# Stick-breaking attention: keep factors held in the PSUM score banks, scanned from PSUM into SBUF, with bank-release waits moved to the scan

A Trainium2 kernel in raw Bass, reviewed for correctness before it was run.

## The reference

~~~python
import jax, jax.numpy as jnp
from jax import lax
import numpy as np
D_MODEL = 1024
BATCH = 1
SEQ = 1024
DEPTH = 2
CHUNK = 64
Q_BLOCK = 2 * CHUNK
N_MIXERS = 2
CONV_WIDTH = 3
MIX_WIDTH = D_MODEL
SB_HEADS = 16
SB_HEAD_DIM = MIX_WIDTH // SB_HEADS
N_MEM = 256
MEM_HEADS = 4
MEM_HEAD_DIM = 128
MEM_WIDTH = MEM_HEADS * MEM_HEAD_DIM
IN_WIDTH = 3 * MIX_WIDTH + MEM_WIDTH
OUT_WIDTH = MIX_WIDTH + MEM_WIDTH
D_FF = -(-(8 * D_MODEL) // (3 * 256)) * 256
N_CONV_LAYERS = (DEPTH + N_MIXERS - 1) // N_MIXERS
EPS = 1e-6
kernel_name = "hybrid_shortconv_stickbreaking_memxattn"
def rmsnorm(x, g):
    xf = x.astype(jnp.float32)
    y = xf * lax.rsqrt(jnp.mean(xf * xf, axis=-1, keepdims=True) + EPS)
    return (y * g.astype(jnp.float32)).astype(x.dtype)
def short_conv_mixer(b_gate, c_gate, u, w_conv):
    y = c_gate * u
    y = lax.conv_general_dilated(
        y, w_conv[:, None, :].astype(y.dtype),
        window_strides=(1,),
        padding=[(CONV_WIDTH - 1, 0)],
        dimension_numbers=("NWC", "WIO", "NWC"),
        feature_group_count=y.shape[-1])
    return b_gate * y
def stick_breaking_attention(q, k, v):
    b, h, s, dh = q.shape
    n_blk = s // Q_BLOCK
    scale = dh ** -0.5
    kf = k.astype(jnp.float32)
    vf = v.astype(jnp.float32)
    q_blocks = q.astype(jnp.float32).reshape(b, h, n_blk, Q_BLOCK, dh).transpose(2, 0, 1, 3, 4)
    key_pos = jnp.arange(s)
    def block(args):
        qb, t0 = args
        t = t0 + jnp.arange(Q_BLOCK)
        mask = key_pos[None, :] < t[:, None]
        z = jnp.einsum("bhqd,bhkd->bhqk", qb, kf) * scale
        log_keep = jnp.where(mask, jax.nn.log_sigmoid(-z), 0.0)
        later = lax.cumsum(log_keep, axis=3, reverse=True) - log_keep
        log_a = jax.nn.log_sigmoid(z) + later
        a = jnp.where(mask, jnp.exp(log_a), 0.0)
        return jnp.einsum("bhqk,bhkd->bhqd", a, vf)
    out = lax.map(block, (q_blocks, jnp.arange(n_blk) * Q_BLOCK))
    return out.transpose(1, 2, 0, 3, 4).reshape(b, h, s, dh).astype(q.dtype)
def memory_cross_attention(q, mem_kv, g_q, g_k):
    b, s, _ = q.shape
    m = mem_kv.shape[1]
    k, v = jnp.split(mem_kv, 2, axis=-1)
    qh = rmsnorm(q.reshape(b, s, MEM_HEADS, MEM_HEAD_DIM), g_q)
    kh = rmsnorm(k.reshape(b, m, MEM_HEADS, MEM_HEAD_DIM), g_k)
    vh = v.reshape(b, m, MEM_HEADS, MEM_HEAD_DIM)
    scores = jnp.einsum("bshd,bmhd->bhsm", qh, kh).astype(jnp.float32) * (MEM_HEAD_DIM ** -0.5)
    p = jax.nn.softmax(scores, axis=-1).astype(vh.dtype)
    o = jnp.einsum("bhsm,bmhd->bshd", p, vh)
    return o.reshape(b, s, MEM_WIDTH)
def setup_inputs(seed: int = 0) -> dict:
    key = jax.random.key(seed)
    ks = jax.random.split(key, 13)
    f32 = jnp.float32
    x = jax.random.normal(ks[0], (BATCH, SEQ, D_MODEL), f32)
    mem = jax.random.normal(ks[1], (BATCH, N_MEM, D_MODEL), f32)
    w_in = jax.random.normal(ks[2], (DEPTH, D_MODEL, IN_WIDTH), f32) * D_MODEL ** -0.5
    w_out = jax.random.normal(ks[3], (DEPTH, OUT_WIDTH, D_MODEL), f32) * OUT_WIDTH ** -0.5
    w_mem_kv = jax.random.normal(ks[4], (DEPTH, D_MODEL, 2 * MEM_WIDTH), f32) * D_MODEL ** -0.5
    w_conv = jax.random.normal(ks[5], (N_CONV_LAYERS, CONV_WIDTH, MIX_WIDTH), f32) * CONV_WIDTH ** -0.5
    w_ffn_in = jax.random.normal(ks[6], (DEPTH, D_MODEL, 2 * D_FF), f32) * D_MODEL ** -0.5
    w_ffn_out = jax.random.normal(ks[7], (DEPTH, D_FF, D_MODEL), f32) * D_FF ** -0.5
    g_mix = 1.0 + 0.02 * jax.random.normal(ks[8], (DEPTH, D_MODEL), f32)
    g_mem = 1.0 + 0.02 * jax.random.normal(ks[9], (DEPTH, D_MODEL), f32)
    g_ffn = 1.0 + 0.02 * jax.random.normal(ks[10], (DEPTH, D_MODEL), f32)
    g_q = 1.0 + 0.02 * jax.random.normal(ks[11], (DEPTH, MEM_HEAD_DIM), f32)
    g_k = 1.0 + 0.02 * jax.random.normal(ks[12], (DEPTH, MEM_HEAD_DIM), f32)
    return {"x": x, "mem": mem, "w_in": w_in, "w_out": w_out, "w_mem_kv": w_mem_kv,
            "w_conv": w_conv, "w_ffn_in": w_ffn_in, "w_ffn_out": w_ffn_out,
            "g_mix": g_mix, "g_mem": g_mem, "g_ffn": g_ffn, "g_q": g_q, "g_k": g_k}
def reference(x, mem, w_in, w_out, w_mem_kv, w_conv, w_ffn_in, w_ffn_out,
              g_mix, g_mem, g_ffn, g_q, g_k):
    b, s, _ = x.shape
    for i in range(DEPTH):
        h = rmsnorm(x, g_mix[i])
        proj = h @ w_in[i]
        p0, p1, p2 = jnp.split(proj[..., :3 * MIX_WIDTH], 3, axis=-1)
        q_mem = proj[..., 3 * MIX_WIDTH:]
        if i % N_MIXERS == 0:
            mixed = short_conv_mixer(p0, p1, p2, w_conv[i // N_MIXERS])
        else:
            def heads(t):
                return t.reshape(b, s, SB_HEADS, SB_HEAD_DIM).transpose(0, 2, 1, 3)
            o = stick_breaking_attention(heads(p0), heads(p1), heads(p2))
            mixed = o.transpose(0, 2, 1, 3).reshape(b, s, MIX_WIDTH)
        mem_kv = rmsnorm(mem, g_mem[i]) @ w_mem_kv[i]
        mem_out = memory_cross_attention(q_mem, mem_kv, g_q[i], g_k[i])
        x = x + jnp.concatenate([mixed, mem_out], axis=-1) @ w_out[i]
        h = rmsnorm(x, g_ffn[i])
        gate, up = jnp.split(h @ w_ffn_in[i], 2, axis=-1)
        x = x + (jax.nn.silu(gate) * up) @ w_ffn_out[i]
    return x
_drawn_inputs = setup_inputs
def setup_inputs(seed=0):
    import zlib
    import numpy as np
    out = dict(_drawn_inputs(seed))
    spreads = {}
    factors = {'g_mem': 8.0, 'g_ffn': 3.366, 'g_q': 8.0, 'g_k': 8.0}
    for name, (base, spread) in spreads.items():
        noise = np.random.default_rng([zlib.crc32(name.encode()), seed]).standard_normal(out[name].shape)
        drawn = base * np.exp(spread * noise) if base else spread * noise
        out[name] = __import__('jax').numpy.asarray(drawn.astype(out[name].dtype))
    for name, factor in factors.items():
        out[name] = (out[name] * factor).astype(out[name].dtype)
    return out
~~~

## The kernel before

This version passed the check below.

Parts that the change does not touch are left out, as marked.

~~~python
from contextlib import ExitStack
import numpy as np
import concourse.bass as bass
from concourse import mybir
F32 = mybir.dt.float32
F32R = mybir.dt.float32r
ALU = mybir.AluOpType
ACT = mybir.ActivationFunctionType
AX_X = mybir.AxisListType.X
P = 128
SEQ, DM, LAYERS = 1024, 1024, 2
KB = DM // P
HALF = 512
NMEM, MHEADS = 256, 4
SHEAD = 64
FF = 2816
FBLK = FF // P
PAIRS = FBLK - 3
PRODUCTS = 7
PARTS = ((0, 4, 4), (8, 12, 4), (16, 19, 3))
DOWN_PAIRS = len(PARTS) * KB // 2
ALL = PAIRS + DOWN_PAIRS
DOWN_ORDER = (0, 3, 2, 1, 0, 1, 2, 3, 0, 1, 2, 3)
TURNS = (ALL - 2) // 2
HALVES = 2 * PRODUCTS
ADDS = PRODUCTS * DOWN_PAIRS
EPS = 1e-6
UCOLS = KB * P
WSLOTS = 3
A_UNITS = 2 * MHEADS
B_UNITS = MHEADS
C_UNITS = 3 * KB
C_LEAD = 4
CONV = (("cu", 1), ("b", 1), ("cu", 2), ("cu", 3), ("b", 3), ("cu", 4), ("cu", 5), ("b", 5), ("cu", 6), ("cu", 7))
CONV_PAIRS = len(CONV)
E_UNITS = 3 * (KB // 2)
FILLED = 12
LEAD = 3
F_UNITS = 2 * LEAD
LAYER_UNITS = B_UNITS + C_UNITS + E_UNITS + F_UNITS
UNITS = LAYERS * (A_UNITS + LAYER_UNITS) - (LAYERS + 1) // 2 * (C_UNITS - C_LEAD)
# ... lines 42 to 79 left out
def trunk(nc, xT, memT, wpack, vectors, out):
# ... lines 81 to 97 left out
    PAIR_SLABS = KB * UNITS
    CONV_SLABS = PAIR_SLABS + 2 * KB * ALL * LAYERS
    def slabs(first, n):
        return wpack[bass.ds(first, n)].rearrange("a d -> (a d)").rearrange("(q d) -> q d", q=P)
    with ExitStack() as ctx:
        arena_bytes = (nc.sbuf_usable_end - nc.sbuf_base) // 32 * 32 - 32
        arena = ctx.enter_context(nc.sbuf_tensor("arena", [P, arena_bytes // 4], F32))
# ... lines 105 to 113 left out
        def sem(name):
            return ctx.enter_context(nc.semaphore(name))
# ... lines 116 to 124 left out
        R = place("R", [P, SEQ], F32)
# ... lines 126 to 147 left out
        Z = cursor[0]
# ... lines 149 to 172 left out
        ME = Z + 48 * K1 + 32
# ... lines 174 to 179 left out
        OFF = Z + 16 * K1 + 32
# ... lines 181 to 198 left out
        ROW = (SEQ - P, SEQ)
# ... lines 200 to 224 left out
        XH, XL = 32 * K1, 64 * K1
        TILE_AT = [(Z, Z + 8 * K1), (Z + 16 * K1, Z + 24 * K1), (Z + 32 * K1, Z + 40 * K1)] + \
# ... lines 227 to 244 left out
        ps = ctx.enter_context(nc.psum_tensor("ps", [P, 8, HALF], F32))
        def banks(b, n=2):
            return ps[:, b:b + n, :].rearrange("p a c -> p (a c)")
        d_kv = nc.dram_tensor("d_kv", (LAYERS, 4, P, MHEADS * NMEM), F32R, kind="Internal").ap()
        d_me = nc.dram_tensor("d_me", (P, MHEADS, SEQ), F32, kind="Internal").ap()
        d_mix = nc.dram_tensor("d_mix", (KB - 1, P, SEQ), F32, kind="Internal").ap()
        d_tile = nc.dram_tensor("d_tile", (len(PARTS), PRODUCTS, P, 4, HALF), F32, kind="Internal").ap()
        d_split = nc.dram_tensor("d_split", (len(PARTS), 3, 2, P, 4, HALF), F32, kind="Internal").ap()
        d_a21 = nc.dram_tensor("d_a21", (LEAD, P, HALF), F32, kind="Internal").ap()
        d_x = nc.dram_tensor("d_x", (P, KB, SEQ), F32, kind="Internal").ap()
# ... lines 255 to 385 left out
        GATED = LEAD + 2 * PAIRS
        SECONDS = [blk for k0, k1, kn in PARTS for blk in range(k1, k1 + kn)]
        SLOT = (0, 2, 3, 1)
# ... lines 389 to 409 left out
        SPLIT_AT = ((3, 6), (0, 3, 6), (0, 3, 6))
        CONVERTED = [[n for n in range(HALVES) if n // 2 not in SPLIT_AT[ch]] for ch in range(len(PARTS))]
        CONVERTED_BEFORE = [sum(map(len, CONVERTED[:ch])) for ch in range(len(PARTS) + 1)]
        HALF_AT = (((), (0,), (1,), (2,), (3,), (4,), (5,), (), (8,), (9,), (10, 11), (), (), ()),) + \
# ... lines 414 to 423 left out
        AB = sum(map(ab_count, range(PAIRS)))
# ... lines 425 to 458 left out
        CHUNKS_BEFORE = [sum(j % 4 + 1 for j in range(it)) for it in range(9)]
        ITEMS, ROWS, CHUNKS = 8, 16, CHUNKS_BEFORE[8]
        FILL = [(4, 4), (2, 2, 1), (3, 1, 1, 1), (0, 2, 1, 1, 1), (4, 4), (2, 2, 1), (3, 1, 1, 1), (1, 4, 0, 0, 0)]
        PIECE_BANK = (3, 7, 1, 3, 7, 1)
        assert sum(map(sum, FILL)) == 6 * KB
        FILL_LAST = [(0, 0), (0, 0, 0), (0, 0, 2, 2), (3, 2, 2, 1, 1), (6, 5), (3, 2, 1), (3, 2, 2, 1), (3, 2, 2, 2, 1)]
        MEM_BANK = (7, 3, 1, 7, 3, 1, 7, 7, 7, 7, 3, 1)
        assert sum(map(sum, FILL_LAST)) == MHEADS * FILLED
        ENDS_LAST = {}
# ... lines 468 to 475 left out
        ENDS = {}
# ... lines 477 to 486 left out
        BATCHES = 4 * MHEADS
# ... lines 488 to 687 left out
        def _(pool):
# ... lines 689 to 719 left out
            for i in range(LAYERS):
# ... lines 721 to 779 left out
                if i % 2 == 1:
# ... lines 781 to 787 left out
                    for par in range(2):
                        for r in range(2):
                            pool.memset(sig[par][r][:, ROW[r] - 1:ROW[r]], 0.0).then_inc(edges_made, 1)
                    def weigh(row, par, r, t):
                        n = key_count(r, t)
                        pool.wait_ge(scanned, row + 1)
                        pool.wait_ge(sig_ready, row + 1)
                        a = sig[par][r][:, ROW[r] - n:ROW[r] - 1]
                        pool.tensor_tensor(a, a, keep[par][r][:, 1:n], ALU.mult).then_inc(a_ready, 1)
                    def pair(hp, last):
                        for it in range(ITEMS):
# ... lines 799 to 859 left out
        def _(act):
# ... lines 861 to 889 left out
            def norm_spread(nu):
                act.wait_ge(spread, nu + 1)
                act.activation(R[:], banks(4 if nu % 2 else 2), ACT.Copy).then_inc(r_ready, 1)
            prep(0)
            act.wait_ge(consts_in, 48)
# ... lines 895 to 906 left out
            for m in range(KB):
                act.activation(mg_hi[1][:, m, :], mem[:, m, :], ACT.Copy, scale=gain[:, 1, 1, m:m + 1]
                               ).then_inc(mg_hi_ready, 1)
            act.wait_ge(mr_ready, 2)
# ... lines 911 to 913 left out
            for i in range(LAYERS):
# ... lines 915 to 926 left out
                for g in range(2):
# ... lines 928 to 937 left out
                    for mb in range(2):
                        act.activation(va_hi[:, mb, g * 2 * P:(g + 1) * 2 * P], ps[:, value_bank(i, g) + mb, 0:2 * P],
                                       ACT.Copy, scale=mcol[:, mb:mb + 1]).then_inc(va_hi_ready, 1)
                act.wait_ge(kstat_full, i + 1)
                act.activation(root[:], ps[:, value_bank(i, 0), 0:KB], ACT.Sqrt, bias=eps[:, 0:1]
                               ).then_inc(kroot_ready, 1)
            for i in range(LAYERS):
# ... lines 945 to 971 left out
                def exps(n):
# ... lines 973 to 976 left out
                    for j in range(2):
                        tb = 2 * (n % 4) + j
                        act.activation(prob[:, b, j, :], ps[:, 4 + b, j * NMEM:(j + 1) * NMEM], ACT.Exp,
                                       bias=nbias[:, b, j:j + 1], scale=rq[:, h % 2, tb:tb + 1],
                                       accum_out=psums[:, b, j:j + 1]).then_inc(exp_done, 1)
                if i == 0:
                    act.wait_ge(xg_lo_ready, 2 * KB)
                    for m in range(KB):
                        act.activation(x[:, m, :], x[:, m, :], ACT.Copy, scale=gain[:, 0, 0, m:m + 1]
                                       ).then_inc(x_scaled, 1)
                    act.wait_ge(kv_stored, 64 * LAYERS)
# ... lines 988 to 1071 left out
                                mixed_hi(m, 1)
                        product(6)
                        act.activation(m0[:, ln[1]], ps[:, xb, :], ACT.Copy).then_inc(c_copied, 1)
                        then(p, 6)
                    prep(u0 + 2)
                    prep(u0 + 3)
                    act.wait_ge(csum_step, 16)
                    for q in (1, 2, 4):
                        sum_hi(q)
                    for q in range(6):
                        granule(q, 0)
                    act.wait_ge(w_used, ue)
                    sum_hi(5)
                    granule(6, 0)
                    for p in range(CONV_PAIRS):
                        conv_pair(p)
                else:
                    def sigmoids(row, par, r, t):
                        n = key_count(r, t)
                        act.wait_ge(z_full, row + 1)
                        z = banks(2 * r)[:, 0:n]
                        act.activation(keep[par][r][:, 0:n], z, ACT.Sigmoid, scale=-1.0).then_inc(keep_ready, 1)
                        act.activation(sig[par][r][:, ROW[r] - n:ROW[r] - 1], z[:, 0:n - 1], ACT.Sigmoid).then_inc(sig_ready, 1)
                    def project(hp, to, piece, b=7):
                        if piece < 4:
                            act.wait_ge(evacuated, hp * 6 + (v0 + piece + 1))
                            half = ln[piece % 2]
                            for other in range(1 + piece // 2):
                                for hh in range(2):
                                    slot, rows, twin = head_place(hh, to)
                                    dst = (sq, sk)[piece // 2]
                                    act.activation(dst[twin if other else rows, slot, half], tf[rows, half], ACT.Copy
                                                   ).then_inc(sqk_hi_ready, 1)
                        if piece >= 6:
                            act.wait_ge(vT_full, hp * 2 + (piece - 5))
                            dst = sv[:, to, 4 * (piece - 6):4 * (piece - 5), :, 0:SHEAD]
                            act.activation(dst, ps[:, b, :].rearrange("p (b h c) -> p b h c", b=4, h=2), ACT.Copy
                                           ).then_inc(vT_hi_ready, 1)
                    def chunk(hp, it, c, first):
                        n, w = CHUNKS_BEFORE[it] + c, chunk_cols(it % 4, c)
                        act.wait_ge(aT_full, hp * CHUNKS + (n + 1))
                        if not (first and n < 2):
                            act.wait_ge(pv_done, hp * CHUNKS + (n - 1))
                        act.activation(aT_hi[:, n % 2].rearrange("p a c -> p (a c)")[:, 0:w], ps[:, 4 + n % 2, 0:w],
                                       ACT.Copy).then_inc(aT_hi_ready, 1)
                    def pair(hp, par, last, first=False):
                        for it in range(ITEMS):
                            t, hh = it % 4, it // 4
                            def ahead(j):
                                item, r = row_ahead(it, j)
                                if not (last and item >= ITEMS):
                                    sigmoids(hp * ROWS + (2 * item + r), item % 2, r, item % 4)
                            late = last and it == ITEMS // 2
                            for c in range(min(t + 1, 2)):
# ... lines 1126 to 1339 left out
        def _(dve):
# ... lines 1341 to 1347 left out
            def split(nu, m, h):
                i, g = nu // 2, 2 * (nu % 2)
                dve.wait_ge(xg_hi_ready, split_count(nu, m, h))
                dve.scalar_tensor_tensor(xg_lo[:, m, ln[h]], x[:, m, ln[h]], gain[:, g, i, m:m + 1],
                                         fp(xg_hi[:, m, ln[h]]), ALU.mult, ALU.subtract).then_inc(xg_lo_ready, 1)
            def reciprocals(ready, done):
                dve.wait_ge(ready[0], ready[1])
# ... lines 1355 to 1357 left out
            def scaled(dst, b, h):
                dve.tensor_tensor(dst, ps[:, b, :], R[:, ln[h]], ALU.mult).then_inc(evacuated, 1)
            dve.memset(eps[:], EPS).then_inc(eps_ready, 1)
            dve.wait_ge(consts_in, 48)
            def memory_lo(i):
                for m in range(KB):
                    dve.wait_ge(mg_hi_ready, KB * i + m + 1)
                    dve.scalar_tensor_tensor(mg_lo[i][:, m, :], mem[:, m, :], gain[:, 1, i, m:m + 1],
                                             fp(mg_hi[i][:, m, :]), ALU.mult, ALU.subtract).then_inc(mg_lo_ready, 1)
            prep(0)
            memory_lo(0)
            prep(1)
            dve.scalar_tensor_tensor(g_qk[:], g_heads[:, 0, :], float(P) ** -0.5, g_heads[:, 1, :],
                                     ALU.mult, ALU.mult).then_inc(gqk_ready, 1)
            prep(2)
            dve.wait_ge(mroot_ready, 2)
# ... lines 1374 to 1388 left out
            for i in range(LAYERS):
# ... lines 1390 to 1406 left out
                for g in range(2):
# ... lines 1408 to 1412 left out
                    for mb in range(2):
                        dve.wait_ge(va_hi_ready, MHEADS * i + 2 * g + mb + 1)
                        cols = slice(g * 2 * P, (g + 1) * 2 * P)
                        dve.scalar_tensor_tensor(
                            va_lo[:, mb, cols], ps[:, value_bank(i, g) + mb, 0:2 * P], mcol[:, mb:mb + 1],
                            fp(va_hi[:, mb, cols]), ALU.mult, ALU.subtract).then_inc(evacuated, 1)
                reciprocals((kroot_ready, i + 1), i + 1)
            for i in range(LAYERS):
# ... lines 1421 to 1430 left out
                def query_root(h):
                    hd = MHEADS * i + h
                    dve.wait_ge(qstat_full, hd + 1)
                    if hd > 0:
                        dve.wait_ge(rq_ready, hd)
                    dve.tensor_tensor(rq_v[:], ps[:, 3, 0:KB], eps_r2[:], ALU.add).then_inc(rqv_ready, 1)
                    dve.wait_ge(rqs_ready, hd + 1)
                    y, s0 = rq[:, h % 2, :], 4 * hd
                    dve.reciprocal(y, rq_s[:]).then_inc(rq_step, 1)
                    dve.wait_ge(rq_step, s0 + 1)
                    dve.tensor_tensor(rq_t[:], rq_v[:], y, ALU.mult).then_inc(rq_step, 1)
                    dve.wait_ge(rq_step, s0 + 2)
                    dve.tensor_tensor(rq_t[:], rq_t[:], y, ALU.mult).then_inc(rq_step, 1)
                    dve.wait_ge(rq_step, s0 + 3)
                    dve.tensor_scalar(rq_t[:], rq_t[:], -0.5, 1.5, ALU.mult, ALU.add).then_inc(rq_step, 1)
                    dve.wait_ge(rq_step, s0 + 4)
                    dve.tensor_tensor(y, y, rq_t[:], ALU.mult).then_inc(rq_ready, 1)
                    dve.wait_ge(rq_ready, hd + 1)
                def maxima(n):
# ... lines 1450 to 1459 left out
                    dve.scalar_tensor_tensor(nbias[:, b, :], smax[:, b, :], -1.0, rq[:, h % 2, tb:tb + 2],
                                             ALU.mult, ALU.mult).then_inc(nbias_ready, 1)
                def normalize(n):
                    b, g = n % 2, BATCHES * i + n
# ... lines 1464 to 1468 left out
                    dve.tensor_tensor(prob[:, b], prob[:, b], rsums[:, b, :].unsqueeze(2).to_broadcast([P, 2, NMEM]),
                                      ALU.mult).then_inc(prob_ready, 1)
                for h in range(2):
                    for half in range(2):
                        query_half(h, half)
                dve.wait_ge(root_ready, 2 * i + 1)
                dve.tensor_scalar(eps_r2[:], ps[:, 5, 0:KB], EPS, EPS, ALU.add, ALU.mult).then_inc(eps_ready, 1)
                dve.wait_ge(eps_ready, i + 2)
                norm(2 * i)
# ... lines 1478 to 1507 left out
                if i % 2 == 0:
# ... lines 1509 to 1530 left out
                    def product_cu(b):
                        dve.wait_ge(conv_step, steps[0])
                        dve.tensor_tensor(cy[:, 2:], cu[:], cc[:], ALU.mult).then_inc(cy_made, 1)
                        dve.wait_ge(cy_made, b + 1)
                        for factor in {0: (), KB - 1: (R, R)}.get(b, (R2,)):
                            own_step()
                            dve.tensor_tensor(cy[:, 2:], cy[:, 2:], factor[:], ALU.mult).then_inc(conv_step, 1)
                    def convolve(b):
                        gate_of = {0: cb, KB - 1: cb7}.get(b, cb if b % 2 else cb2)
                        if b > 0:
                            dve.wait_ge(mix_stored, 16 * b)
                        own_step()
                        dve.tensor_scalar(mixbuf[:], cy[:, 2:], taps[:, 2, b:b + 1], None, ALU.mult).then_inc(conv_step, 1)
                        for j in (1, 0):
                            own_step()
                            dve.scalar_tensor_tensor(mixbuf[:], cy[:, j:j + SEQ], taps[:, j, b:b + 1], mixbuf[:],
                                                     ALU.mult, ALU.add).then_inc(conv_step, 1)
                        if b in (0, KB - 1):
                            dve.wait_ge(conv_step, steps[0])
                        else:
                            own_step()
                            dve.tensor_tensor(mixbuf[:], mixbuf[:], R[:], ALU.mult).then_inc(conv_step, 1)
                            dve.wait_ge(conv_step, steps[0])
                        dve.tensor_tensor(mixbuf[:], mixbuf[:], gate_of[:], ALU.mult).then_inc(conv_done, 1)
                    def after_pair(p):
                        if p < 0:
# ... lines 1557 to 1564 left out
                    def conv_pair(p):
                        xb, yb, zb = conv_banks(p)
                        m0, m1 = conv_dst(p)
                        def add(q, dst, b, source):
                            dve.wait_ge(product_done, PRODUCTS * p + q + 1)
                            dve.wait_ge(c_copied, 4 * p + source)
                            dve.tensor_tensor(dst, dst, ps[:, b, :], ALU.add).then_inc(c_added, 1)
                        after_pair(p - 1)
                        for q in range(3):
                            then(p, q)
                        add(3, m0[:, ln[0]], yb, 1)
                        then(p, 3)
                        if p == CONV_PAIRS - 1:
                            for n in range(4):
                                mixed_lo(n)
                            prep(ue)
                        add(4, m1[:, ln[1]], xb, 2)
                        then(p, 4)
                        if p == CONV_PAIRS - 1:
                            for n in range(4, 6):
                                mixed_lo(n)
                        add(5, m1[:, ln[0]], zb, 3)
                        then(p, 5)
                        then(p, 6)
# ... lines 1589 to 1596 left out
                    own_step()
                    dve.tensor_tensor(R2[:], R[:], R[:], ALU.mult).then_inc(conv_step, 1)
                    for n, q in enumerate((1, 2, 4)):
                        sum_lo(n + 1, q)
                    lead_out(1)
                    for q in range(3):
                        granule(q, 0)
                    lead_out(2)
                    for q in range(3, 6):
                        granule(q, 0)
                    dve.wait_ge(evacuated, v0 + 6)
                    product_cu(0)
                    convolve(0)
                    lead_out(3)
                    sum_lo(4, 5)
                    granule(6, 0)
                    for p in range(CONV_PAIRS):
                        conv_pair(p)
                else:
                    def scan(row, par, r, t, ones=fence):
                        n, width = key_count(r, t), ones.shape[1]
                        dve.wait_ge(keep_ready, row + 1)
                        k = keep[par][r][:, 0:n][:, ::-1]
                        dve.tensor_tensor_scan(k, k, ones[:, width - n:width][:, ::-1], 0.0, ALU.mult, ALU.add
                                               ).then_inc(scanned, 1)
                    def project(hp, piece, b=7):
                        part, h = piece // 2, piece % 2
                        if h == 0:
                            dve.wait_ge(bank_full, hp * 3 + (f0 + part + 1))
                        else:
                            dve.wait_ge(w_used, hp * 3 + (u0 + part + 1))
                        if part > 0:
                            dve.wait_ge(sqk_lo_ready, hp * 8 + (4 * part - 2 + 2 * h))
                        if part == 2:
                            dve.wait_ge(sqk_hi_ready, hp * 12 + (8 + 4 * h))
                        if part == 0:
                            dve.scalar_tensor_tensor(tf[:, ln[h]], ps[:, b, :], float(SHEAD) ** -0.5,
                                                     R[:, ln[h]], ALU.mult, ALU.mult).then_inc(evacuated, 1)
                        else:
                            scaled(tf[:, ln[h]], b, h)
                    def lo_part(hp, to, piece):
                        part, half = piece // 2, ln[piece % 2]
                        for hh in range(2):
                            slot, rows, twin = head_place(hh, to)
                            hi, lo = ((sq[rows, slot, half], sq[twin, slot, half]),
# ... lines 1642 to 1656 left out
                    def pair(hp, par, last, first=False):
                        for it in range(ITEMS):
# ... lines 1659 to 1675 left out
                            def ahead(j):
                                item, r = row_ahead(it, j)
                                if not (last and item >= ITEMS):
                                    scan(hp * ROWS + (2 * item + r), item % 2, r, item % 4)
                            late = last and it == ITEMS // 2
                            if not (last and it == ITEMS - 1):
# ... lines 1682 to 1717 left out
                            dve.wait_ge(o_low_ready, hp * ITEMS + (it + 1))
                            dve.tensor_tensor(dst, ps[0:SHEAD, 6, 0:2 * P], o_low[rows, :], ALU.add
                                              ).then_inc(o_sum_ready, 1)
                            if not last and it == 3:
# ... lines 1722 to 1759 left out
                def add_pair(pm, block, fn, un):
                    for j in range(4):
# ... lines 1762 to 1765 left out
                        xs = block(j // 2)[:, ln[j % 2]]
                        dve.tensor_tensor(xs, xs, ps[:, j, :], ALU.add).then_inc(evacuated, 1)
                def add_mixed(pm):
                    for j in range(4):
                        xs = x[:, 2 * pm + j // 2, ln[j % 2]]
                        dve.tensor_tensor(xs, xs, pieces[4 * pm + j], ALU.add).then_inc(piece_added, 1)
                    for j in range(4):
                        if j % 2 == 0:
# ... lines 1774 to 1777 left out
                        xs = x[:, 2 * pm + j // 2, ln[j % 2]]
                        dve.tensor_tensor(xs, xs, ps[:, j, :], ALU.add).then_inc(evacuated, 1)
                        if j % 2 == 1:
                            prep(u0 + 2 * pm + 6 + j // 2)
# ... lines 1782 to 1809 left out
                for m in (KB - 2, KB - 1):
                    for h in range(2):
                        n = 2 * KB * nu + 2 * m + h
                        dve.wait_ge(sq_ready, n + 1)
                        dve.wait_ge(acc_added, max(n - 1, 2 * KB * nu + 2 * (KB - 2)))
                        dve.tensor_tensor(R[:, ln[h]], R[:, ln[h]], squares[1][:, h, :], ALU.add).then_inc(acc_added, 1)
                prep(u0 + 2)
                norm(nu)
# ... lines 1818 to 1834 left out
                def gated(dst, blk):
                    dve.wait_ge(evacuated, v0 + 4 * blk + 4)
                    dve.wait_ge(silu_done, s0 + blk + 1)
                    dve.tensor_tensor(dst[:], gate[:], up[:], ALU.mult).then_inc(prod_ready, 1)
                def mix(dst, a, b, op):
                    dve.tensor_tensor(dst, a, b, op).then_inc(mixed, 1)
                quad = [[x[:, 4 * kh:4 * kh + 4, ln[h]] for kh in range(2)] for h in range(2)]
                for m in range(KB):
                    dve.scalar_tensor_tensor(x[:, m, :], x[:, m, :], gain[:, 2, i, m:m + 1], R[:],
                                             ALU.mult, ALU.mult).then_inc(xn_ready, 1)
                    if m == 4:
                        prep(u0 + 3)
# ... lines 1847 to 1927 left out
                def pair(c):
                    xb, yb, zb = (3 * (c % 2) + j for j in range(3))
                    a0 = 3 * (PAIRS * i + c)
                    ch, second, k = place_of(c)
                    def add(q, dst, b, source):
                        dve.wait_ge(product_done, p0 + PRODUCTS * c + q + 1)
                        dve.wait_ge(copied, a0 + source)
                        dve.tensor_tensor(dst, dst, ps[:, b, :], ALU.add).then_inc(added, 1)
                    product_lo(c - 1)
                    sums(c - 1)
# ... lines 1938 to 1956 left out
                def down_add(e, q):
# ... lines 1958 to 1967 left out
                    xs = x[:, m0 + dm, ln[h]]
                    dve.tensor_tensor(xs, xs, ps[:, b, :], ALU.add).then_inc(x_added, 1)
                for c in range(PAIRS):
                    pair(c)
# ... lines 1972 to 2002 left out
        def _(pe):
# ... lines 2004 to 2085 left out
            for i in range(LAYERS):
# ... lines 2087 to 2211 left out
                            pe.wait_ge(evacuated, v0 + 3 + 3 * p)
                        else:
                            pe.wait_ge(c_copied, 4 * (p - 1))
                            pe.wait_ge(c_added, 3 * (p - 1))
                        if p == CONV_PAIRS - 1:
                            pe.wait_ge(evacuated, v0 + 2 * C_LEAD)
                        conv_product(p, 0, xb, True)
                        conv_product(p, 1, zb, True)
                        pe.wait_ge(c_copied, 4 * p + 1)
                        conv_product(p, 2, xb, False)
                        conv_product(p, 3, yb, True)
                        pe.wait_ge(c_copied, 4 * p + 3)
                        conv_product(p, 4, xb, False)
                        conv_product(p, 5, zb, False)
                        pe.wait_ge(c_added, 3 * p + 2)
                        conv_product(p, 6, xb, False)
                    pe.wait_ge(c_copied, 4 * (CONV_PAIRS - 1))
                    pe.wait_ge(c_added, 3 * (CONV_PAIRS - 1))
                else:
                    def z(row, par, hh, r, t, first):
                        if not first:
                            pe.wait_ge(sig_ready, row - 1)
                        slot = head_place(hh, par)[0]
                        q = slice((2 * t + r) * P, (2 * t + r + 1) * P)
                        n = key_count(r, t)
                        for c in range(0, n, HALF):
                            w = min(HALF, n - c)
                            o = ps[:, 2 * r + c // HALF, :]
                            pe.matmul(o[:, 0:w], sq[:, slot, q], sk[:, slot, c:c + w], start=True, stop=False)
                            scored = pe.matmul(o[:, 0:w], sq[:, slot, q], sk_lo[slot][:, c:c + w], start=False, stop=True)
                        scored.then_inc(z_full, 1)
                    def project(hp, piece, ks=range(KB), first=False, start=False):
                        part, h = piece // 2, piece % 2
                        s = (u0 + part) % WSLOTS
                        if 0 in ks:
                            if h == 0:
                                pe.wait_ge(w_lo_ready, hp * 3 + (u0 + part + 1))
                            if not first:
                                free = hp * ROWS + (ROWS // 2 * (piece // 3) - ROWS)
                                if piece % 3 == 0:
                                    if piece == 0:
                                        pe.wait_ge(evacuated, hp * 6 + v0)
                                    if piece == 3 or not start:
                                        pe.wait_ge(sig_ready, free)
                                elif piece == 1:
                                    pe.wait_ge(vT_lo_ready, hp * 2)
                                elif piece == 4:
                                    pe.wait_ge(evacuated, hp * 6 + (v0 + 2))
                                else:
                                    pe.wait_ge(sig_ready, free + (ROWS // 2 - 1))
                        for k in ks:
                            c = slice(k * P, (k + 1) * P)
                            last = three(ps[:, piece if first else PIECE_BANK[piece], :], w_hi[s][:, c], w_lo[s][:, c],
                                         xg_hi[:, k, ln[h]], xg_lo[:, k, ln[h]], k == 0, k == KB - 1)
                            if k == KB - 1:
                                last.then_inc(bank_full if h == 0 else w_used, 1)
                    def turn_values(hp, n, b0=7):
                        pe.wait_ge(evacuated, hp * 6 + (v0 + 6))
                        if n == 1 and b0 == 7:
                            pe.wait_ge(vT_lo_ready, hp * 2 + 1)
                        for b in range(4):
                            tok = slice((4 * n + b) * P, (4 * n + b + 1) * P)
                            last = pe.transpose(ps[:, b0, b * P:(b + 1) * P], tf[:, tok], ident[:])
                        last.then_inc(vT_full, 1)
                    def turn(hp, it, c, par, first):
                        n = CHUNKS_BEFORE[it] + c
                        if c == 0:
                            pe.wait_ge(a_ready, hp * ROWS + (2 * it + 2))
                        if not (first and n < 2):
                            pe.wait_ge(aT_lo_ready, hp * CHUNKS + (n - 1))
                        at = ((0, 0), (0, 1), (1, 1)) if c == it % 4 else ((0, 0), (0, 1), (1, 0), (1, 1))
# ... lines 2283 to 2292 left out
                        for kk in range(2):
                            v = sv[:, par, 2 * c + kk, it // 4, :]
                            edge = c == t and kk == 1
                            o = ps[:, 6, P:2 * P] if edge else ps[:, 6, 0:2 * P]
                            cols = slice(0, P) if edge else slice(0, 2 * P)
                            pe.matmul(o, v, aT_hi[:, n % 2, kk, cols], start=(c == 0 and kk == 0), stop=False)
                            last = pe.matmul(o, v, aT_lo[:, n % 2, kk, cols], start=False, stop=edge)
                        last.then_inc(pv_done, 1)
                    def memory_steps(step, n):
                        ue, fe, ve = base["E", i]
                        for n_ in range(step, step + n):
                            p, k = divmod(n_, MHEADS)
                            pm, a, h = p // 4, p % 4 // 2, p % 2
                            s = (ue + pm) % WSLOTS
                            if k == 0:
                                if p % 4 == 0:
                                    pe.wait_ge(w_lo_ready, ue + pm + 1)
                                earlier = [j for j in range(p) if MEM_BANK[j] == MEM_BANK[p]]
                                if earlier:
                                    pe.wait_ge(evacuated, ve + earlier[-1] + 1)
                                if p in (1, 2):
                                    pe.wait_ge(sig_ready, (KB - 1) * ROWS + 6 + (3 - p))
                                elif p in (10, 11):
                                    pe.wait_ge(sig_ready, (KB - 1) * ROWS + 14 + (12 - p))
                            if p == 0:
                                pe.wait_ge(extra_lo_ready, 4 + k + 1)
                            c = slice((2 * k + a) * P, (2 * k + a + 1) * P)
                            last = three(ps[:, MEM_BANK[p], :], w_hi[s][:, c], w_lo[s][:, c],
                                         mf_hi[:, k, ln[h]], mf_lo[:, k, ln[h]], k == 0, k == MHEADS - 1)
                            if k == MHEADS - 1:
                                last.then_inc(bank_full if p % 4 < 3 else w_used, 1)
                    def pair(hp, par, last, first=False):
                        steps = [0]
                        def fill(n):
                            if last:
                                memory_steps(steps[0], n)
                                steps[0] += n
                            while n > 0 and not last:
                                piece, k = divmod(steps[0], KB)
                                k1 = min(k + n, KB)
                                project(hp + 1, piece, range(k, k1), start=first)
                                steps[0] += k1 - k
                                n -= k1 - k
                        for it in range(ITEMS):
                            t = it % 4
                            def ahead(j):
# ... lines 2339 to 2345 left out
                                if (item, r) == (ITEMS, 0):
# ... lines 2347 to 2349 left out
                                    pe.wait_ge(sqk_hi_ready, hp * 12 + 24)
                                z(hp * ROWS + (2 * item + r), par if item < ITEMS else 1 - par, item % ITEMS // 4, r, item % 4,
                                  False)
                            late = last and it == ITEMS // 2
# ... lines 2354 to 2395 left out
                BLOCK_HALVES = ((0, 0), (0, 1), (1, 0), (1, 1))
                def memory_part(u, more):
                    s = u % WSLOTS
                    pe.wait_ge(w_lo_ready, more + (u + 1))
                    for a in range(2):
                        for h in range(2):
# ... lines 2402 to 2405 left out
                            last.then_inc(w_used if a == 1 and h == 1 else bank_full, 1)
                def mixed_part(u, more, first, free, alone):
                    for ks in (range(KB - 1), range(KB - 1, KB)) if first else (range(KB),):
                        for a, h in ((0, 0), (1, 0), (0, 1), (1, 1)) if first and 0 in ks else BLOCK_HALVES:
# ... lines 2410 to 2412 left out
                            if not first:
                                pe.wait_ge(evacuated, free + (2 * a + h + 1))
                            for k in ks:
                                if first and a == 0:
# ... lines 2417 to 2523 left out
def kernel(x, mem, w_in, w_out, w_mem_kv, w_conv, w_ffn_in, w_ffn_out, g_mix, g_mem, g_ffn, g_q, g_k):
# ... lines 2525 to 2539 left out
    ap = {n: nc.dram_tensor(n, a.shape, F32, kind="ExternalInput").ap() for n, a in arrays.items()}
    out = nc.dram_tensor("out", (P, KB, SEQ), F32, kind="ExternalOutput").ap()
# ... lines 2542 to 2546 left out
~~~

## The change

ScalarE now writes `sig` first and then overwrites the score rows in PSUM with sigmoid(-z), so its second output goes to the nearer memory. VectorE runs the reversed product scan from the PSUM banks and writes only the finished result into `keep`. Because a score bank now lives until its scan has read it, TensorE takes the bank back on `scanned` instead of `sig_ready`.

~~~diff
--- before.py
+++ after.py
@@ -1089,10 +1089,10 @@
                     def sigmoids(row, par, r, t):
                         n = key_count(r, t)
                         act.wait_ge(z_full, row + 1)
                         z = banks(2 * r)[:, 0:n]
-                        act.activation(keep[par][r][:, 0:n], z, ACT.Sigmoid, scale=-1.0).then_inc(keep_ready, 1)
                         act.activation(sig[par][r][:, ROW[r] - n:ROW[r] - 1], z[:, 0:n - 1], ACT.Sigmoid).then_inc(sig_ready, 1)
+                        act.activation(z, z, ACT.Sigmoid, scale=-1.0).then_inc(keep_ready, 1)
                     def project(hp, to, piece, b=7):
                         if piece < 4:
                             act.wait_ge(evacuated, hp * 6 + (v0 + piece + 1))
                             half = ln[piece % 2]
@@ -1615,10 +1615,10 @@
                 else:
                     def scan(row, par, r, t, ones=fence):
                         n, width = key_count(r, t), ones.shape[1]
                         dve.wait_ge(keep_ready, row + 1)
-                        k = keep[par][r][:, 0:n][:, ::-1]
-                        dve.tensor_tensor_scan(k, k, ones[:, width - n:width][:, ::-1], 0.0, ALU.mult, ALU.add
+                        k, out_ = banks(2 * r)[:, 0:n][:, ::-1], keep[par][r][:, 0:n][:, ::-1]
+                        dve.tensor_tensor_scan(out_, k, ones[:, width - n:width][:, ::-1], 0.0, ALU.mult, ALU.add
                                                ).then_inc(scanned, 1)
                     def project(hp, piece, b=7):
                         part, h = piece // 2, piece % 2
                         if h == 0:
@@ -2229,9 +2229,9 @@
                     pe.wait_ge(c_added, 3 * (CONV_PAIRS - 1))
                 else:
                     def z(row, par, hh, r, t, first):
                         if not first:
-                            pe.wait_ge(sig_ready, row - 1)
+                            pe.wait_ge(scanned, row - 1)
                         slot = head_place(hh, par)[0]
                         q = slice((2 * t + r) * P, (2 * t + r + 1) * P)
                         n = key_count(r, t)
                         for c in range(0, n, HALF):
@@ -2251,15 +2251,15 @@
                                 if piece % 3 == 0:
                                     if piece == 0:
                                         pe.wait_ge(evacuated, hp * 6 + v0)
                                     if piece == 3 or not start:
-                                        pe.wait_ge(sig_ready, free)
+                                        pe.wait_ge(scanned, free)
                                 elif piece == 1:
                                     pe.wait_ge(vT_lo_ready, hp * 2)
                                 elif piece == 4:
                                     pe.wait_ge(evacuated, hp * 6 + (v0 + 2))
                                 else:
-                                    pe.wait_ge(sig_ready, free + (ROWS // 2 - 1))
+                                    pe.wait_ge(scanned, free + (ROWS // 2 - 1))
                         for k in ks:
                             c = slice(k * P, (k + 1) * P)
                             last = three(ps[:, piece if first else PIECE_BANK[piece], :], w_hi[s][:, c], w_lo[s][:, c],
                                          xg_hi[:, k, ln[h]], xg_lo[:, k, ln[h]], k == 0, k == KB - 1)
@@ -2310,11 +2310,11 @@
                                 earlier = [j for j in range(p) if MEM_BANK[j] == MEM_BANK[p]]
                                 if earlier:
                                     pe.wait_ge(evacuated, ve + earlier[-1] + 1)
                                 if p in (1, 2):
-                                    pe.wait_ge(sig_ready, (KB - 1) * ROWS + 6 + (3 - p))
+                                    pe.wait_ge(scanned, (KB - 1) * ROWS + 6 + (3 - p))
                                 elif p in (10, 11):
-                                    pe.wait_ge(sig_ready, (KB - 1) * ROWS + 14 + (12 - p))
+                                    pe.wait_ge(scanned, (KB - 1) * ROWS + 14 + (12 - p))
                             if p == 0:
                                 pe.wait_ge(extra_lo_ready, 4 + k + 1)
                             c = slice((2 * k + a) * P, (2 * k + a + 1) * P)
                             last = three(ps[:, MEM_BANK[p], :], w_hi[s][:, c], w_lo[s][:, c],
~~~

## The check

The check is the build for the chip, then a run in the instruction-level simulator with its race detector on. The run must end, and the outputs must be finite and agree with the reference within bounds. The ways it can end:

A. it passes
B. a data race: two accesses to the same memory (SBUF, PSUM or DRAM) that nothing orders, a PSUM bank conflict among them
C. a semaphore race: a wait that different increments can meet, or an increment or clear that is not ordered with a wait and can change what the wait sees
D. deadlock or hang: instructions wait on each other for ever, whether the build finds the cycle, the simulator stops, or the run times out
E. NaN or inf turns up in an output or on the way
F. wrong values: finite, but they differ from the reference by more than the check allows
G. a read of memory that was never written or still holds another tile's data, or an access out of bounds
H. the build refuses the kernel: no space, an operand or instruction that the hardware rules do not allow, or a check of the builder such as low-precision accumulation
I. the chip stops the program with an error

## The review, before the run

**Score banks 0–3.** TensorE writes them in `z`, ScalarE reads them twice and overwrites them, and VectorE reads them last.
- The write is ordered by `act.wait_ge(z_full, row + 1)`, the scan by `dve.wait_ge(keep_ready, row + 1)`, and reuse by `pe.wait_ge(scanned, row - 1)`.
- Row and row-2 share a bank pair. Row-2's scan brings `scanned` to row-1, so the count is exact.
- `scanned` implies the second activation finished, and with it the earlier `sig` read. The old code also relied on ScalarE completing in order.

**Borrowed banks 1 and 3.** Rows use these when n exceeds 512.
- The `project(hp + 1, …)` fills wait for hp*16 (piece 0), hp*16+7 (piece 2, row 6), hp*16+8 (piece 3, row 7) and hp*16+15 (piece 5, row 14). Each is the last wide row that used that bank.
- `memory_steps` waits for 8 and 7 (p = 1, 2), then 16 and 15 (p = 10, 11), past (KB-1)*ROWS. These match rows 7, 6, 15 and 14.
- All four visible release sites besides `z` moved to `scanned`.
- Work after the last item's first `turn` is covered: its `a_ready` wait requires `weigh`, which waits for both `scanned` and `sig_ready`.

**`keep`.** Its only writer is now VectorE, later than ScalarE wrote it before. Pool's previous read reaches that write through `a_ready`, `turn`, the later `z`, `z_full` and `keep_ready`. `weigh` still waits for the scan, and columns 1:n are fully written.

**`sig`.** It is written earlier than before within the row, but still after the same `z_full` wait. The zero column at `ROW[r] - 1` stays outside the write.

**Semaphores.** `scanned`, `keep_ready` and `sig_ready` each get one increment per row from a single engine. Rows number continuously over eight pairs of 16, and only one layer takes this branch, so no wait can be met by a foreign increment.

**Same-engine order on ScalarE.** The `sig` activation reads z, and the next one writes z with no wait between them. This is write-after-read on an in-order streaming engine, and the second activation consumes no result of the first. The Trainium skill's VectorE page reports the same-engine hazard for read-after-write, which this is not. A stricter detector could object: `project` on VectorE waits on its own `sqk_lo_ready` before reusing `tf`.

**Deadlock.** This place deserves the least trust. TensorE now depends on the position of scans in VectorE's queue.
- A cycle needs a scan queued behind VectorE work that waits for TensorE work issued after the new wait.
- For `z`, row-2's scan is one item's worth of lookahead earlier, since all three engines step through `row_ahead` two rows per item.
- The tightest fills start piece 2 in item 2 and piece 5 in item 6. With `FILL` (3, 1, 1, 1) they begin in the second slot and need rows 6 and 14 scanned.
- If VectorE's `ahead` calls follow the same chunk order as TensorE's, the scan needs only TensorE work already issued. The interleaving and the first pair's prologue are not shown, so this stays a residual risk.

**Operand rules.** The Trainium skill's PSUM page lets ScalarE write 4-byte PSUM data and gives VectorE one PSUM tensor input. `ps` is F32, the fence is the other scan input, and n is at most 1024 over two adjacent banks. The reversed slice is the form already used on `keep`.

**PSUM written-bits.** ScalarE writes leave them alone, and each new score group opens with `start=True`, so old keep values cannot be accumulated into.

**Numerics.** Sigmoid(-z) is computed from intact fp32 z. The in-place map is elementwise, and the scan recurrence, direction and fence are unchanged. No new NaN source or unwritten read appears.

Chances: A 0.63, B 0.14, C 0.01, D 0.12, E 0.01, F 0.03, G 0.02, H 0.03, I 0.01.

Forecast: A

## The result

The version failed with a data race.

~~~text
RaceCondition: Single-core race (core 0)
WRITE(ps) without proper synchronization with prior op READ(ps) which is Activation instruction #889, but this WRITE is only synchronized with Activation instructions through #887.
Prior Instruction I-4120 : ACT Activation wait:S[z_full]>=1 out=[dt.float32@sig00_144_set+768:[[896, 128], [1, 127]]] in=[dt.float32@ps_set:[[4096, 128], [1, 127]], 0, 1, 0] func=ActivationFunctionType.Sigmoid  update:S[sig_ready]++1
Current Instruction I-4121 : ACT Activation out=[dt.float32@ps_set:[[4096, 128], [1, 128]]] in=[dt.float32@ps_set:[[4096, 128], [1, 128]], 0, -1, 0] func=ActivationFunctionType.Sigmoid  update:S[keep_ready]++1
~~~

## The repair

A later version passed the same check. Against the failing version:

~~~diff
--- before.py
+++ after.py
@@ -1085,18 +1085,19 @@
                     granule(6, 0)
                     for p in range(CONV_PAIRS):
                         conv_pair(p)
                 else:
                     def sigmoids(row, par, r, t):
                         n = key_count(r, t)
                         act.wait_ge(z_full, row + 1)
                         z = banks(2 * r)[:, 0:n]
                         act.activation(sig[par][r][:, ROW[r] - n:ROW[r] - 1], z[:, 0:n - 1], ACT.Sigmoid).then_inc(sig_ready, 1)
+                        act.wait_ge(sig_ready, row + 1)
                         act.activation(z, z, ACT.Sigmoid, scale=-1.0).then_inc(keep_ready, 1)
                     def project(hp, to, piece, b=7):
                         if piece < 4:
                             act.wait_ge(evacuated, hp * 6 + (v0 + piece + 1))
                             half = ln[piece % 2]
                             for other in range(1 + piece // 2):
                                 for hh in range(2):
                                     slot, rows, twin = head_place(hh, to)
                                     dst = (sq, sk)[piece // 2]
~~~

## Why

**The fault.** It lies in two adjacent lines of ScalarE's `sigmoids`:

- `act.activation(sig[par][r][:, ROW[r] - n:ROW[r] - 1], z[:, 0:n - 1], ACT.Sigmoid).then_inc(sig_ready, 1)` reads the score bank.
- `act.activation(z, z, ACT.Sigmoid, scale=-1.0).then_inc(keep_ready, 1)` writes the same bank, with no wait in between.

Before the change both activations read `z` and wrote to different SBUF buffers. Two reads of one place by ScalarE need no order. Making the second one in place turned read-then-read into read-then-write. Taking `sig` first was necessary, since `sig` must see the scores, but program order was then the only thing keeping the write behind the read.

**How the message comes about.** The prior instruction waits on `S[z_full]>=1`. The code waits for `row + 1`, so this is row 0. Its output starts at `sig00` + 768, which is `ROW[0]` = 1024 - 128 = 896, less n = 128. It reads 127 columns of `ps` from offset 0. The current instruction writes 128 columns of `ps` from offset 0, so 127 columns overlap.

The write carries no wait of its own. The tool says it is "only synchronized with Activation instructions through #887", while the read is #889. Issue order between two activations on ScalarE does not count as completion for this detector. The same pair stands in every row; the report names only this one.

**The repair.** One line was added between the two activations: `act.wait_ge(sig_ready, row + 1)`. Among the lines shown, only the `sig` activation increments `sig_ready`, once per row, so the value `row + 1` means this row's read has completed. The write is held until then. ScalarE waits for an instruction ahead of it in its own queue, so the wait cannot close a cycle. This is a real completion order, not a way of hiding the accesses from the checker.

**Lines that have nothing to do with it.** These are the scan that reads `banks(2 * r)` and writes `keep`, and the moves from `sig_ready` to `scanned` in `z`, `project` and `memory_steps`. The repair leaves them all as they were, and the repaired version passes. That run also shows no deadlock and no wrong values from them.

**What the evidence does not settle.** It does not show what #888 is. It does not show what the added wait costs in time. It does not show what values the failing version would have produced, since the run ended at the race.

## On a chip

Nothing shown settles whether a chip would give wrong data here. The Trainium skill's page "ScalarE: Activation LUTs" measures back-to-back ACTIVATEs overlapping by about 93 ns, so the second may start before the first has finished. Both walk the same columns in the same order, however, and no page measures a write overtaking the read of an earlier instruction on the same engine, so the evidence is the checker's objection alone.

## The review in hindsight

The review found the exact pair of instructions and then set it aside: "This is write-after-read on an in-order streaming engine, and the second activation consumes no result of the first." Its forecast rests on the race detector granting order between two instructions of one engine. It closed the point on the ground that the measured hazard is read-after-write, which speaks of the chip, while the check runs a detector. It even wrote "A stricter detector could object", yet gave B only 0.14 and named deadlock as the place deserving least trust.

The shown code pointed the other way. In many of the lines shown VectorE waits on its own semaphores between dependent steps, and not only before reads of fresh results. `product_cu` has `dve.wait_ge(conv_step, steps[0])` before it overwrites `cy`, which `convolve` read on the same engine. Comparing the old and new access pairs in `sigmoids` would have shown that the old pair needed no such wait and the new one did.

The review's counts for `scanned` and the bank releases agree with the repaired run. Its remark that `scanned` implies the earlier `sig` read finished holds in the repaired version, where the added wait orders the two activations; for the failing version it rests on ScalarE completing in order, which the run did not test. Either way it does not help the later activation's own write.

## What to carry to other kernels

When an instruction is changed to work in place, list the earlier readers of that buffer again, those on the same engine included. Two reads that needed no order become a read followed by a write. In raw code checked by this race detector, issue order between compute instructions on an engine such as ScalarE or VectorE is not completion: the later write needs a wait that shows the earlier read has completed, such as one on that read's own semaphore, or an explicit drain. Here the waits placed for other engines, however exact, did not supply it.
